# A change to a kernel

A Trainium2 kernel in Tile. Each change is traced through the code before it is run; then its result is given, and at the end why.

## The inputs

From the reference program:

~~~python
D_MODEL = 1024
BATCH = 1
SEQ = 1024
DEPTH = 1
CHUNK = 64
N_MEM = 256
MEM_HEADS = 4
MEM_HEAD_DIM = D_MODEL // MEM_HEADS
MIX_WIDTH = D_MODEL
HG_WIDTH = MIX_WIDTH // 2
HG_HEADS = 4
HG_HEAD_DIM = HG_WIDTH // HG_HEADS
SB_WIDTH = MIX_WIDTH - HG_WIDTH
SB_HEADS = 8
SB_HEAD_DIM = SB_WIDTH // SB_HEADS
SB_BLOCK = 128
D_FF = 2816
IN_COLS = 4 * HG_WIDTH + 3 * SB_WIDTH
EPS = 1e-6
kernel_name = "hybrid_hgrn2_stickbreaking_macaron_layer"
_drawn_inputs = setup_inputs
def setup_inputs(seed: int = 0) -> dict:
    key = jax.random.key(seed)
    ks = jax.random.split(key, 24)
    f32 = jnp.float32
    def w(k, shape, fan_in, gain=1.0):
        return (jax.random.normal(k, shape, f32) * (gain * fan_in ** -0.5)).astype(f32)
    def norm_gain(k, shape):
        return (1.0 + 0.02 * jax.random.normal(k, shape, f32)).astype(f32)
    return {
        "x": jax.random.normal(ks[0], (BATCH, SEQ, D_MODEL), f32),
        "mem": jax.random.normal(ks[1], (BATCH, N_MEM, D_MODEL), f32),
        "ffn1_norm": norm_gain(ks[2], (DEPTH, D_MODEL)),
        "ffn1_w_gu": w(ks[3], (DEPTH, D_MODEL, 2 * D_FF), D_MODEL),
        "ffn1_w_down": w(ks[4], (DEPTH, D_FF, D_MODEL), D_FF),
        "mix_norm": norm_gain(ks[5], (DEPTH, D_MODEL)),
        "w_in": w(ks[6], (DEPTH, D_MODEL, IN_COLS), D_MODEL),
        "hg_lb_raw": (0.5 * jax.random.normal(ks[7], (DEPTH + 1, HG_WIDTH), f32)).astype(f32),
        "hg_gnorm": norm_gain(ks[8], (DEPTH, HG_WIDTH)),
        "sb_gnorm": norm_gain(ks[9], (DEPTH, SB_WIDTH)),
        "w_out": w(ks[10], (DEPTH, MIX_WIDTH, D_MODEL), MIX_WIDTH),
        "mem_q_norm": norm_gain(ks[11], (DEPTH, D_MODEL)),
        "mem_kv_norm": norm_gain(ks[12], (DEPTH, D_MODEL)),
        "mem_w_q": w(ks[13], (DEPTH, D_MODEL, D_MODEL), D_MODEL),
        "mem_w_kv": w(ks[14], (DEPTH, D_MODEL, 2 * D_MODEL), D_MODEL),
        "mem_w_o": w(ks[15], (DEPTH, D_MODEL, D_MODEL), D_MODEL),
        "ffn2_norm": norm_gain(ks[16], (DEPTH, D_MODEL)),
        "ffn2_w_gu": w(ks[17], (DEPTH, D_MODEL, 2 * D_FF), D_MODEL),
        "ffn2_w_down": w(ks[18], (DEPTH, D_FF, D_MODEL), D_FF),
        "final_norm": norm_gain(ks[19], (D_MODEL,)),
    }
def setup_inputs(seed=0):
    import zlib
    import numpy as np
    out = dict(_drawn_inputs(seed))
    spreads = {}
    factors = {'ffn1_norm': 5.357,
     'mix_norm': 2.816,
     'hg_gnorm': 8.0,
     'sb_gnorm': 14.311,
     'mem_q_norm': 8.0,
     'mem_kv_norm': 8.0,
     'ffn2_norm': 8.0,
     'final_norm': 8.052}
    for name, (base, spread) in spreads.items():
        noise = np.random.default_rng([zlib.crc32(name.encode()), seed]).standard_normal(out[name].shape)
        drawn = base * np.exp(spread * noise) if base else spread * noise
        out[name] = __import__('jax').numpy.asarray(drawn.astype(out[name].dtype))
    for name, factor in factors.items():
        out[name] = (out[name] * factor).astype(out[name].dtype)
    return out
~~~

## The kernel

This version passes the check below.

~~~python
from contextlib import ExitStack
from itertools import chain
import concourse.bass as bass
import concourse.tile as tile
from concourse import mybir
from concourse._compat import with_exitstack
F32 = mybir.dt.float32
F32R = mybir.dt.float32r
I32 = mybir.dt.int32
U32 = mybir.dt.uint32
AF = mybir.ActivationFunctionType
ALU = mybir.AluOpType
AX = mybir.AxisListType
PSUM = bass.MemoryType.PSUM
DRAM = bass.MemoryType.DRAM
P = 128
T = 1024
D = 1024
DC = D // P
H = 512
FF = 2816
FC = FF // P
NM = 256
EPS = 1e-6
RSQRT_SEED = float(0x5F3759DF)
@with_exitstack
def hybrid_layer(ctx, tc, x, mem, ffn1_norm, ffn1_w_gu, ffn1_w_down, mix_norm, w_in, hg_lb_raw,
                 hg_gnorm, sb_gnorm, w_out, mem_q_norm, mem_kv_norm, mem_w_q, mem_w_kv, mem_w_o,
                 ffn2_norm, ffn2_w_gu, ffn2_w_down, final_norm, out):
    nc = tc.nc
    x, mem, out = x[0], mem[0], out[0]
    ffn1_w_gu, ffn1_w_down, ffn2_w_gu, ffn2_w_down = ffn1_w_gu[0], ffn1_w_down[0], ffn2_w_gu[0], ffn2_w_down[0]
    w_in, w_out, mem_w_q, mem_w_kv, mem_w_o = w_in[0], w_out[0], mem_w_q[0], mem_w_kv[0], mem_w_o[0]
    def pool(stack, name, bufs=1, space=None, side=None):
        kw = {} if space is None else {"space": space}
        if side:
            kw["side"] = side
        return stack.enter_context(tc.tile_pool(name=name, bufs=bufs, reuse_waits="tile", **kw))
    const = pool(ctx, "const")
    small = pool(ctx, "small")
    wraw = pool(ctx, "wraw", 2)
    mw = pool(ctx, "mw", 3)
    xp = pool(ctx, "xp")
    hp = pool(ctx, "hp")
    dram = pool(ctx, "spill", 1, DRAM)
    accp = pool(ctx, "accp")
    mixc = ctx.enter_context(ExitStack())
    maskp = pool(mixc, "maskp", 1, side="right")
    ident = const.tile([P, P], F32, name="ident")
    nc.gpsimd.memset(ident, 0.0)
    nc.gpsimd.affine_select(out=ident, in_=ident, compare_op=ALU.not_equal, fill=1.0, base=0,
                            pattern=[[-1, P]], channel_multiplier=1)
    GF1, GMIX, GMQ, GMKV, GF2, GFIN, GHG, GSB, GLB = 0, 8, 16, 24, 32, 40, 48, 52, 56
    NG = 64
    G = const.tile([P, NG], F32, name="G")
    lb = const.tile([P, 4], F32, name="lb")
    oml = const.tile([P, 4], F32, name="oml")
    gains = [(GF1, ffn1_norm[0]), (GMIX, mix_norm[0]), (GMQ, mem_q_norm[0]), (GMKV, mem_kv_norm[0]),
             (GF2, ffn2_norm[0]), (GFIN, final_norm), (GHG, hg_gnorm[0]), (GSB, sb_gnorm[0]), (GLB, hg_lb_raw[0]),
             (GLB + 4, hg_lb_raw[1])]
    def load_gain(eng, grow, r0, v):
        n = v.shape[0] // P
        eng.dma_start(out=grow[r0:r0 + n, :], in_=v.rearrange("(a p) -> a p", p=P))
    def split(pl, tag, src, shape=None, eng=None, bufs=None, ends="hl"):
        shape = shape or [P, src.shape[-1]]
        hi, lo = (pl.tile(shape, F32R, name=tag + end, bufs=bufs) for end in ends)
        nc.scalar.activation(hi, src, AF.Copy)
        (eng or nc.vector).tensor_tensor(lo, src, hi.bitcast(F32), op=ALU.subtract)
        return hi, lo
    def load_cols(pl, w, cols, width=P, k0=0, kn=DC, eng=None):
        n = len(cols) * width
        raw = wraw.tile([P, kn, n], F32, name="wraw")
        wv = w.rearrange("(k p) c -> p k c", p=P)
        for i, c0 in enumerate(cols):
            nc.sync.dma_start(out=raw[:, :, i * width:(i + 1) * width], in_=wv[:, k0:k0 + kn, c0:c0 + width])
        return split(pl, "w", raw, [P, kn, n], eng)
    def load_rows(pl, w, r0, tag="w", eng=None):
        raw = wraw.tile([P, D], F32, name="wraw")
        nc.sync.dma_start(out=raw, in_=w[r0:r0 + P, :])
        return split(pl, tag, raw, [P, D], eng)
    def mm3(ps, lhs, rhs, start, stop):
        (lh, ll), (rh, rl) = lhs, rhs
        nc.tensor.matmul(ps, lh, rh, start=start, stop=False)
        nc.tensor.matmul(ps, lh, rl, start=False, stop=False)
        nc.tensor.matmul(ps, ll, rh, start=False, stop=stop)
    def proj_steps(ps, unit, h, order=range(DC)):
        wh, wl = unit
        for n, k in enumerate(order):
            mm3(ps, (wh[:, k, :], wl[:, k, :]), h[k], n == 0, n == DC - 1)
            yield
    def proj(ps, unit, h, order=range(DC)):
        for _ in proj_steps(ps, unit, h, order):
            pass
    def interleave(main, steps, fill, units):
        done = 0
        for i, _ in enumerate(main):
            while done < (i + 1) * units // steps:
                done += 1
                next(fill, None)
        for _ in fill:
            pass
    def rsqrt(ss, n, scale, keep=""):
        ms = small.tile([P, n], F32, name=f"ms{n}")
        y = small.tile([P, n], F32, name=f"y{n}{keep}", bufs=1 if keep else 3)
        u = small.tile([P, n], F32, name=f"u{n}")
        b = small.tile([P, n], I32, name=f"b{n}")
        nc.vector.tensor_scalar(ms, ss, scale, EPS, op0=ALU.mult, op1=ALU.add)
        nc.vector.tensor_scalar(b, ms.bitcast(I32), 1, None, op0=ALU.logical_shift_right)
        nc.vector.tensor_scalar(y.bitcast(I32), b, -1.0, RSQRT_SEED, op0=ALU.mult, op1=ALU.add)
        for _ in range(3):
            nc.vector.tensor_tensor(u, y, y, op=ALU.mult)
            nc.vector.scalar_tensor_tensor(u, u, -0.5, ms, op0=ALU.mult, op1=ALU.mult)
            nc.vector.scalar_tensor_tensor(y, u, 1.5, y, op0=ALU.add, op1=ALU.mult)
        return y
    xT = {}
    def arrive(c, hf, g0, sqp, acc, lift=True):
        sq = (accp if hf else sqp).tile([P, H], F32, name="sqa") if hf not in acc else sqp.tile([P, H], F32, name="sq", bufs=2)
        nc.scalar.activation(sq, xT[c, hf], AF.Square)
        if hf in acc:
            nc.gpsimd.tensor_tensor(acc[hf], acc[hf], sq, op=ALU.add)
        else:
            acc[hf] = sq
        if lift:
            lift_chunk(c, hf, g0)
    def lift_chunk(c, hf, g0):
        g = G[:, g0 + c:g0 + c + 1]
        hi = hp.tile([P, H], F32R, name=f"hh{c}_{hf}")
        lo = hp.tile([P, H], F32R, name=f"hl{c}_{hf}")
        nc.scalar.activation(hi, xT[c, hf], AF.Copy, scale=g)
        nc.vector.scalar_tensor_tensor(lo, xT[c, hf], g, hi.bitcast(F32), op0=ALU.mult, op1=ALU.subtract)
        hT[hf][c] = (hi, lo)
    def inv_rms(hf, acc, psn, tag):
        ps = psn.tile([P, H], F32, name=tag)
        for t in range(4):
            nc.tensor.matmul(ps[:, t:t + 1], acc[hf][:, t * P:(t + 1) * P], ones, start=True, stop=True)
        return rsqrt(ps[:, 0:4], 4, 1.0 / D, f"h{hf}")
    def spread(y, psn, tag, rp, name):
        ps = psn.tile([P, H], F32, name=tag)
        for t in range(4):
            nc.tensor.matmul(ps[:, t * P:(t + 1) * P], y[:, t:t + 1].broadcast_to([P, P]), ident,
                             start=True, stop=True)
        rs = rp.tile([P, H], F32, name=name)
        nc.scalar.activation(rs, ps, AF.Copy)
        return rs
    hT = [[None] * DC, [None] * DC]
    f1 = ctx.enter_context(ExitStack())
    f1_pools = pool(f1, "wd", 3), pool(f1, "psg", 4, PSUM)
    frp = pool(f1, "frp", 1, side="right")
    rs1, first = [None, None], []
    with ExitStack() as st:
        io = pool(st, "io", 1)
        ps0 = pool(st, "ps0", 3, PSUM)
        psn = pool(st, "psn0", 1, PSUM, "right")
        grow = io.tile([DC, P], F32, name="grow0")
        load_gain(nc.sync, grow, *gains[0])
        first.append(load_cols(mw, ffn1_w_gu, [0], eng=None))
        tok = [io.tile([P, D], F32, name=f"xt{i}") for i in range(8)]
        for i in range(8):
            nc.sync.dma_start(out=tok[i], in_=x[i * P:(i + 1) * P, :])
        gp = psn.tile([P, H], F32, name="nm")
        nc.tensor.transpose(gp[:, 0:DC], grow, ident[0:DC, 0:DC])
        nc.vector.tensor_copy(G[:, 0:DC], gp[:, 0:DC])
        lifts = []
        for hf in range(2):
            for c in range(DC):
                ps = ps0.tile([P, H], F32, name="tp")
                for i in range(4):
                    nc.tensor.transpose(ps[:, i * P:(i + 1) * P], tok[4 * hf + i][:, c * P:(c + 1) * P], ident)
                g = G[:, GF1 + c:GF1 + c + 1]
                hi = hp.tile([P, H], F32R, name=f"hh{c}_{hf}")
                lo = hp.tile([P, H], F32R, name=f"hl{c}_{hf}")
                lifted = nc.scalar.activation(hi, ps, AF.Copy, scale=g)
                nc.vector.scalar_tensor_tensor(lo, ps, g, hi.bitcast(F32), op0=ALU.mult, op1=ALU.subtract)
                hT[hf][c] = (hi, lo)
                xT[c, hf] = xp.tile([P, H], F32, name=f"x{c}_{hf}")
                if c % 3:
                    nc.vector.tensor_copy(xT[c, hf], ps)
                else:
                    nc.scalar.activation(xT[c, hf], ps, AF.Copy)
            if hf == 0:
                first.append(load_cols(mw, ffn1_w_gu, [FF], eng=nc.gpsimd))
            else:
                first.append(load_rows(f1_pools[0], ffn1_w_down, 0, "d", eng=nc.gpsimd))
            lifts.append(lifted.ins)
        for hf in range(2):
            ss = small.tile([P, 4], F32, name="ss4", bufs=2)
            for i in range(4):
                junk = io.tile([P, D], F32, name="xsc", bufs=2)
                with tc.issue_after(lifts[hf]):
                    nc.scalar.activation(junk, tok[4 * hf + i], AF.Square, accum_out=ss[:, i:i + 1])
            rs1[hf] = spread(rsqrt(ss, 4, 1.0 / D), psn, "nm", frp, f"fr{hf}")
        grow = io.tile([NG, P], F32, name="grow")
        nc.gpsimd.memset(grow, 0.0)
        for r0, v in gains[1:]:
            load_gain(nc.gpsimd, grow, r0, v)
        gp = psn.tile([P, H], F32, name="nm")
        nc.tensor.transpose(gp[:, 0:NG], grow, ident[0:NG, 0:NG])
        nc.vector.tensor_copy(G[:, DC:NG], gp[:, DC:NG])
        ones = const.tile([P, 1], F32, name="ones")
        nc.gpsimd.memset(ones, 1.0)
        halves = const.tile([P, 2], F32, name="halves")
        nc.gpsimd.memset(halves, 0.0)
        nc.gpsimd.memset(halves[0:64, 0:1], 1.0)
        nc.gpsimd.memset(halves[64:128, 1:2], 1.0)
        swap = maskp.tile([P, P], F32R, name="swap")
        nc.scalar.activation(swap[:, 0:64], ident[:, 64:128], AF.Copy)
        nc.scalar.activation(swap[:, 64:128], ident[:, 0:64], AF.Copy)
        masks = {}
        for m in (1, 2, 4, 8, 16):
            mk = maskp.tile([P, P // 2], F32, name=f"mask{m}")
            nc.gpsimd.memset(mk, 1.0)
            nb = P // (2 * m)
            nc.gpsimd.affine_select(out=mk, in_=mk, compare_op=ALU.is_ge, fill=0.0, base=0,
                                    pattern=[[-2 * m, nb], [0, m]], channel_multiplier=1)
            nc.gpsimd.affine_select(out=mk, in_=mk, compare_op=ALU.is_ge, fill=0.0, base=m - 1,
                                    pattern=[[2 * m, nb], [0, m]], channel_multiplier=-1)
            masks[m] = mk
    def lower_bound(after):
        mx = small.tile([P, 4], F32, name="lbm")
        e0 = small.tile([P, 8], F32, name="lbe")
        nc.vector.tensor_tensor(mx, G[:, GLB:GLB + 4], G[:, GLB + 4:GLB + 8], op=ALU.max)
        for r in range(2):
            nc.vector.tensor_tensor(e0[:, 4 * r:4 * r + 4], G[:, GLB + 4 * r:GLB + 4 * r + 4], mx, op=ALU.subtract)
        with tc.issue_after(after):
            nc.scalar.activation(e0, e0, AF.Exp)
        nc.vector.tensor_tensor(mx, e0[:, 0:4], e0[:, 4:8], op=ALU.add)
        nc.vector.reciprocal(mx, mx)
        nc.vector.tensor_tensor(lb, e0[:, 0:4], mx, op=ALU.mult)
        nc.vector.tensor_scalar(oml, lb, -1.0, 1.0, op0=ALU.mult, op1=ALU.add)
    ms = {}
    def normalise_memory(psp, tag, ap):
        for k in "hl":
            ms[k] = dram.tile([P, DC, 2, P], F32, name=f"ms{k}")
        for i in range(2):
            mt = wraw.tile([P, D], F32, name="wraw")
            nc.sync.dma_start(out=mt, in_=mem[i * P:(i + 1) * P, :])
            ss = small.tile([P, 2], F32, name="mss", bufs=2)
            for b in range(2):
                junk = psp.tile([P, H], F32, name=tag)
                nc.scalar.activation(junk, mt[:, b * H:(b + 1) * H], AF.Square, accum_out=ss[:, b:b + 1])
            nc.vector.tensor_tensor(ss[:, 0:1], ss[:, 0:1], ss[:, 1:2], op=ALU.add)
            nc.vector.tensor_scalar(mt, mt, rsqrt(ss[:, 0:1], 1, 1.0 / D), None, op0=ALU.mult)
            for b in range(2):
                ps = psp.tile([P, H], F32, name=tag)
                hi, lo = (ap.tile([P, H], F32R, name=n) for n in ("a0h", "a0l"))
                for c in range(4):
                    nc.tensor.transpose(ps[:, c * P:(c + 1) * P], mt[:, (4 * b + c) * P:(4 * b + c + 1) * P], ident)
                for c in range(4):
                    g = G[:, GMKV + 4 * b + c:GMKV + 4 * b + c + 1]
                    cols = slice(c * P, (c + 1) * P)
                    nc.scalar.activation(hi[:, cols], ps[:, cols], AF.Copy, scale=g)
                    nc.vector.scalar_tensor_tensor(lo[:, cols], ps[:, cols], g, hi[:, cols].bitcast(F32),
                                                   op0=ALU.mult, op1=ALU.subtract)
                for k, t in (("h", hi), ("l", lo)):
                    nc.sync.dma_start(out=ms[k][:, 4 * b:4 * b + 4, i, :],
                                      in_=t.bitcast(F32).rearrange("p (c t) -> p c t", c=4))
            yield
    def add_rows_steps(psd, group, rows, hf, scale, done=None):
        for d in range(DC):
            ps = psd.tile([P, H], F32, name="dn")
            for n, (a, w) in enumerate(zip(group, rows)):
                wsl = (w[0][:, d * P:(d + 1) * P], w[1][:, d * P:(d + 1) * P])
                mm3(ps, wsl, a, n == 0, n == len(group) - 1)
                yield
            nc.vector.scalar_tensor_tensor(xT[d, hf], ps, scale, xT[d, hf], op0=ALU.mult, op1=ALU.add)
            if done:
                done(d, hf)
    def add_rows(*args):
        for _ in add_rows_steps(*args):
            pass
    def swiglu(rs, w_gu, w_down, pools, done, tail, first=None, late=None):
        dp, psg = pools
        with ExitStack() as st:
            ap = pool(st, "af", 4)
            sc = pool(st, "fsc", 2)
            sqp = pool(st, "fsq", 1)
            psd = pool(st, "psd", 3, PSUM)
            psn = pool(st, "psnf", 1, PSUM, "right")
            acc = {}
            group = []
            for c in range(FC):
                if c == 0 and first:
                    gate, up, down = first
                else:
                    eng = nc.gpsimd if first and c == 1 else None
                    gate = load_cols(mw, w_gu, [c * P], eng=eng)
                    up = load_cols(mw, w_gu, [FF + c * P], eng=eng)
                    down = load_rows(dp, w_down, c * P, "d", eng=eng)
                act = []
                for hf in range(2):
                    ps = psg.tile([P, H], F32, name="gu")
                    proj(ps, gate, hT[hf])
                    if late and (c, hf) == (0, 1):
                        late(psn, "nm")
                    s = sc.tile([P, H], F32, name="s")
                    nc.vector.tensor_tensor(s, ps, rs[hf], op=ALU.mult)
                    silu = nc.scalar.activation(s, s, AF.Silu)
                    if first and (c, hf) == (8, 0):
                        lower_bound(silu.ins)
                    nc.gpsimd.tensor_tensor(s, s, rs[hf], op=ALU.mult)
                    act.append(s)
                if first and c == 10:
                    side = normalise_memory(psg, "gu", ap)
                if first and c >= 10:
                    next(side, None)
                a = []
                for hf in range(2):
                    ps = psg.tile([P, H], F32, name="gu")
                    proj(ps, up, hT[hf])
                    nc.vector.tensor_tensor(act[hf], act[hf], ps, op=ALU.mult)
                    a.append(split(ap, f"a{hf}", act[hf], [P, H]))
                group.append((a, down))
                if len(group) == 2:
                    last = c == FC - 1
                    for hf in range(2):
                        def finished(d, hf):
                            done(d, hf, sqp, acc)
                            if (d, hf) == (3, 1):
                                tail(0, acc, psn, psg, ap)
                        add_rows(psd, [g[0][hf] for g in group], [g[1] for g in group], hf, 0.5, finished if last else None)
                    group = []
            return tail(1, acc, psn, psg, ap)
    ys, rs = [None, None], [None, None]
    def to_mixers(hf, acc, psn, psg, ap):
        for c in range(DC):
            xs[c, hf] = dram.tile([P, H], F32, name=f"xs{c}_{hf}")
            nc.sync.dma_start(out=xs[c, hf], in_=xT[c, hf])
        def scales(psn, tag):
            ys[hf] = inv_rms(hf, acc, psn, tag)
            rs[hf] = spread(ys[hf], psn, tag, xp, f"x3_{hf}")
        return scales if hf else scales(psn, "nm")
    xs = {}
    late = swiglu(rs1, ffn1_w_gu, ffn1_w_down, f1_pools, lambda d, hf, sqp, acc: arrive(d, hf, GMIX, sqp, acc), to_mixers, first)
    f1.close()
    mixed = {}
    def head_rms(psp, tag, sq, pair, dim):
        n = 2 if pair else 1
        ps = psp.tile([P, H], F32, name=tag)
        for t in range(4):
            nc.tensor.matmul(ps[:, n * t:n * (t + 1)], sq[:, t * P:(t + 1) * P], halves if pair else ones,
                             start=True, stop=True)
        y = rsqrt(ps[:, 0:4 * n], 4 * n, 1.0 / dim)
        yield
        yield
        bc = psp.tile([P, H], F32, name=tag)
        for t in range(4):
            for e in range(n):
                w = P // n
                nc.tensor.matmul(bc[e * w:(e + 1) * w, t * P:(t + 1) * P],
                                 y[:, n * t + e:n * t + e + 1].broadcast_to([P, w]), ident, start=True, stop=True)
        yield
        return bc
    def sb_proj(p, r):
        for n, c0 in (("q", 2048 + P * p), ("k", 2560 + P * p)):
            unit = load_cols(mw, w_in, [c0])
            for hf in range(2):
                ps = psa.tile([P, H], F32, name="acc")
                yield from proj_steps(ps, unit, hT[hf])
                nc.vector.tensor_tensor(ps, ps, rs[hf], op=ALU.mult)
                pair = [sbk.tile([P, H], F32R, name=f"s{n}{hf}{e}") for e in range(2)]
                for e, t in enumerate(pair):
                    own, other = (slice(64 * i, 64 * i + 64) for i in (e, 1 - e))
                    nc.scalar.activation(t[own, :], ps[own, :], AF.Copy)
                    if n == "q":
                        nc.vector.tensor_tensor(t[other, :], ps[own, :], t[own, :].bitcast(F32), op=ALU.subtract)
                    else:
                        nc.scalar.activation(t[other, :], ps[own, :], AF.Copy)
                if n == "k":
                    lo = accp.tile([P, H], F32R, name="sqa") if hf else sbp.tile([P, H], F32R, name="skl")
                    for e, t in enumerate(pair):
                        own = slice(64 * e, 64 * e + 64)
                        nc.vector.tensor_tensor(lo[own, :], ps[own, :], t[own, :].bitcast(F32), op=ALU.subtract)
                    r["kl", hf] = lo
                r[n, hf] = pair
        units = [load_cols(mw, w_in, [3072 + P * p, 1024 + P * p], k0=k0, kn=4) for k0 in (0, 4)]
        for jj in range(4):
            ps = psa.tile([P, 2, 2 * P], F32, name="acc")
            for q in range(2):
                t0 = (2 * jj + q) % 4 * P
                hh = hT[jj // 2]
                for k in range(DC):
                    wh, wl = units[k // 4]
                    lhs = (hh[k][0][:, t0:t0 + P], hh[k][1][:, t0:t0 + P])
                    mm3(ps[:, q, :], lhs, (wh[:, k % 4, :], wl[:, k % 4, :]), k == 0, k == DC - 1)
                    if k % 2:
                        yield
            v = sbk.tile([P, 2, 2 * P], F32R, name=("v0h", "v0l", "v1h", "v1l")[jj])
            iv = hgp.tile([P, 2, P], F32, name=f"i{jj}")
            for q in range(2):
                y = ys[jj // 2][:, (2 * jj + q) % 4:(2 * jj + q) % 4 + 1]
                vh = v[:, q, :].rearrange("p (a b) -> p a b", b=64)[:, 0::3, :]
                vl = v[:, q, :].rearrange("p (a b) -> p a b", b=64)[:, 1:3, :]
                src = ps[:, q, 0:P].rearrange("p (e r) -> p e r", e=2)
                nc.scalar.activation(vh, src, AF.Copy, scale=y)
                nc.vector.scalar_tensor_tensor(vl, src, y, vh.bitcast(F32), op0=ALU.mult, op1=ALU.subtract)
                nc.scalar.activation(iv[:, q, :], ps[:, q, P:2 * P], AF.Copy, scale=y)
            r["v", jj] = v
            r["i", jj] = iv
    SB_PROJ_UNITS = 64
    nb_ = [0]
    def b_tile(p):
        nb_[0] += 1
        n = nb_[0] % 6
        if n < 4 or p == 3:
            return sbp.tile([P, H], F32, name="b", bufs=4)
        return xp.tile([P, H], F32, name=("x7_0", "x7_1")[n - 4])
    def sb_attend(p, r):
        groups = [(hf, e, g) for hf in range(2) for e in range(2) for g in (2 * hf, 2 * hf + 1)]
        w = {}
        halfway = {}
        later = []
        def z_steps(hf, e, g):
            rows = slice(64 * e, 64 * e + 64)
            for t in (2 * g, 2 * g + 1):
                width = (t + 1) * P
                carry = None
                qs = slice(t % 4 * P, t % 4 * P + P)
                q = r["q", t // 4][e]
                for s0 in ((0,) if width <= H else (H, 0)):
                    n = min(width - s0, H)
                    nn = max(n, 2 * P)
                    k, kl = r["k", s0 // H][e], r["kl", s0 // H]
                    z = psz.tile([P, H], F32, name="z")
                    nc.tensor.matmul(z[:, 0:nn], q[:, qs], k[:, 0:nn], start=True, stop=False)
                    nc.tensor.matmul(z[:, 0:nn], q[rows, qs], kl[rows, 0:nn], start=False, stop=True)
                    om = sbp.tile([P, H], F32, name="om", bufs=2)
                    b = b_tile(p)
                    nc.scalar.activation(om[:, 0:n], z[:, 0:n], AF.Sigmoid, scale=-0.125)
                    nc.scalar.activation(b[:, 0:n], z[:, 0:n], AF.Sigmoid, scale=0.125)
                    if carry is None:
                        dg = slice(n - P, n)
                        for a, fill in ((om, 1.0), (b, 0.0)):
                            nc.gpsimd.affine_select(out=a[:, dg], in_=a[:, dg], compare_op=ALU.is_gt, fill=fill,
                                                    base=0, pattern=[[-1, P]], channel_multiplier=1)
                    rev = om[:, n - 1::-1]
                    nc.vector.tensor_tensor_scan(rev, rev, rev, 1.0 if carry is None else carry,
                                                 op0=ALU.mult, op1=ALU.bypass)
                    nc.vector.tensor_tensor(b[:, 0:n - 1], b[:, 0:n - 1], om[:, 1:n], op=ALU.mult)
                    if carry is not None:
                        nc.vector.tensor_tensor(b[:, n - 1:n], b[:, n - 1:n], carry, op=ALU.mult)
                    carry = om[:, 0:1]
                    w[hf, e, t, s0 // H] = b
                    yield
        def turn(hf, e, g, jj):
            diag = jj == g
            tr = pst.tile([P, H], F32, name="tr")
            offs = {2 * jj: 2 * P if diag else 0, 2 * jj + 1: 0 if diag else 2 * P}
            for j in (2 * jj, 2 * jj + 1):
                for t in (2 * g, 2 * g + 1):
                    if j > t:
                        continue
                    c0 = offs[j] + (t % 2) * P
                    nc.tensor.transpose(tr[:, c0:c0 + P], w[hf, e, t, j // 4][:, j % 4 * P:j % 4 * P + P], ident)
            lo = P if diag else 0
            wh = sbk.tile([P, H], F32R, name="wh", bufs=2)
            wl = sbk.tile([P, H], F32R, name="wl", bufs=2)
            if diag:
                nc.gpsimd.memset(wh[:, 0:P].bitcast(F32), 0.0)
                nc.gpsimd.memset(wl[:, 0:P].bitcast(F32), 0.0)
            nc.scalar.activation(wh[:, lo:H], tr[:, lo:H], AF.Copy)
            nc.vector.tensor_tensor(wl[:, lo:H], tr[:, lo:H], wh[:, lo:H].bitcast(F32), op=ALU.subtract)
            return wh, wl, offs
        def values(hf, e, g, jj, turned):
            wh, wl, offs = turned
            for j in (2 * jj, 2 * jj + 1):
                ws = slice(offs[j], offs[j] + 2 * P)
                vv = r["v", jj][:, j % 2, e * P:(e + 1) * P]
                oo = halfway[hf, e][:, g % 2 * 2 * P:(g % 2 + 1) * 2 * P]
                nc.tensor.matmul(oo, vv, wh[:, ws], start=j == 0 and g % 2 == 0, stop=False, skip_group_check=True)
                nc.tensor.matmul(oo, vv, wl[:, ws], start=False, stop=False, skip_group_check=True)
        def finish_head(hf, e):
            o = halfway[hf, e]
            rows = slice(64 * e, 64 * e + 64)
            other = slice(64 - 64 * e, 128 - 64 * e)
            low = sbk.tile([P, H], F32R, name="wh", bufs=2)
            nc.scalar.activation(low[other, :], o[other, :], AF.Copy)
            yield
            nc.tensor.matmul(o, swap[other, :], low[other, :], start=False, stop=True, skip_group_check=True)
            if e == 0:
                halfway["sq", hf] = msc.tile([P, H], F32, name="sq")
                halfway["ob", hf] = xp.tile([P, H], F32, name=f"x{4 + p}_{hf}")
            sq, ob = halfway["sq", hf], halfway["ob", hf]
            nc.scalar.activation(sq[rows, :], o[rows, :], AF.Square)
            nc.scalar.activation(ob[rows, :], o[rows, :], AF.Copy, scale=G[rows, GSB + p:GSB + p + 1])
            yield
            if e == 1:
                bc = yield from head_rms(pst, "tr", sq, True, 64)
                mixed[4 + p, hf] = ob
                nc.vector.tensor_tensor(ob, ob, bc, op=ALU.mult)
        yield from z_steps(*groups[0])
        for i, (hf, e, g) in enumerate(groups):
            if g % 2 == 0:
                halfway[hf, e] = None
            nxt = z_steps(*groups[i + 1]) if i + 1 < len(groups) else iter(())
            turned = {}
            for jj in range(g + 2):
                if jj <= g:
                    turned[jj] = turn(hf, e, g, jj)
                    for l in later:
                        next(l, None)
                    yield
                    if next(nxt, 1) is None:
                        yield
                if jj >= 1:
                    if halfway[hf, e] is None:
                        for l in later:
                            for _ in l:
                                yield
                        later = []
                        halfway[hf, e] = pso.tile([P, H], F32, name="so")
                    values(hf, e, g, jj - 1, turned[jj - 1])
                    yield
            yield from nxt
            if g % 2:
                later.append(finish_head(hf, e))
        for l in later:
            yield from l
    SB_STEPS = 80
    def hg_proj(n, r):
        uq, uf, ug = [load_cols(mw, w_in, [c0 + P * n]) for c0 in (0, 512, 1536)]
        for hf in range(2):
            ps = psa.tile([P, H], F32, name="acc")
            yield from proj_steps(ps, uq, hT[hf])
            r["hq", hf] = hgp.tile([P, H], F32, name="hq", bufs=2)
            nc.vector.tensor_tensor(r["hq", hf], ps, rs[hf], op=ALU.mult)
        for hf in range(2):
            ps = psa.tile([P, H], F32, name="acc")
            yield from proj_steps(ps, uf, hT[hf])
            f = hgp.tile([P, H], F32, name="hf", bufs=2)
            k = hgp.tile([P, H], F32, name="hk", bufs=2)
            nc.vector.tensor_tensor(f, ps, rs[hf], op=ALU.mult)
            nc.scalar.activation(f, f, AF.Sigmoid)
            nc.vector.tensor_scalar(f, f, oml[:, n:n + 1], lb[:, n:n + 1], op0=ALU.mult, op1=ALU.add)
            nc.vector.tensor_scalar(k, f, -1.0, 1.0, op0=ALU.mult, op1=ALU.add)
            r["hf", hf], r["hk", hf] = f, k
        for hf in range(2):
            ps = psa.tile([P, H], F32, name="acc")
            yield from proj_steps(ps, ug, hT[hf], (2, 3, 0, 1, 4, 5, 6, 7))
            gs = hgp.tile([P, H], F32, name="hg", bufs=2)
            sg = hgp.tile([P, H], F32, name="hA", bufs=2)
            nc.vector.tensor_tensor(gs, ps, rs[hf], op=ALU.mult)
            nc.scalar.activation(sg, gs, AF.Sigmoid)
            nc.vector.scalar_tensor_tensor(gs, sg, G[:, GHG + n:GHG + n + 1], gs, op0=ALU.mult, op1=ALU.mult)
            r["hg", hf] = gs
    HG_PROJ_UNITS = 48
    def hg_attend(n, r):
        sl = [slice(j * P, (j + 1) * P) for j in range(4)]
        A, tots = {}, {}
        def scores(hf):
            a = psz.tile([P, H], F32, name="z")
            k, q = r["hk", hf], r["hq", hf]
            for j in range(4):
                nc.tensor.matmul(a[:, sl[j]], k[:, sl[j]], q[:, sl[j]], start=True, stop=True)
            return a.rearrange("p (j t) -> p j t", j=4)
        def pair_scores(hf, m):
            a = psz.tile([P, H], F32, name="z")
            nb = P // (2 * m)
            k = r["hk", hf]
            if m >= 32:
                for b in range(nb):
                    rows = slice(2 * m * b, 2 * m * b + m)
                    for j in range(4):
                        k0 = j * P + 2 * m * b
                        nc.tensor.matmul(a[rows, j * m:(j + 1) * m], k[:, k0:k0 + m], r["hq", hf][:, k0 + m:k0 + 2 * m],
                                         start=True, stop=True)
                    nc.scalar.activation(A[hf][rows, :, 2 * m * b + m:2 * m * (b + 1)],
                                         a[rows, 0:4 * m].rearrange("p (j t) -> p j t", j=4), AF.Copy)
                return
            q = r["hq", hf].rearrange("p (j b h r) -> p j b h r", j=4, h=2, r=m)[:, :, :, 1, :]
            for j in range(4):
                nc.tensor.matmul(a[:, j * 64:(j + 1) * 64], k[:, sl[j]], q[:, j], start=True, stop=True)
            dst = A[hf].rearrange("p j (b h r) -> p j b h r", h=2, r=m)[:, :, :, 1, :]
            src = a[:, 0:4 * 64].rearrange("p (j b r) -> p j b r", j=4, r=m)
            mk = masks[m].bitcast(U32).unsqueeze(1).broadcast_to([P, 4, 64]).rearrange("p j (b r) -> p j b r", r=m)
            nc.vector.copy_predicated(dst, mk, src)
        for hf in range(2):
            A[hf] = hgp.tile([P, 4, P], F32, name="hA", bufs=2)
            a = scores(hf)
            q, f = r["hq", hf], r["hf", hf]
            nc.vector.tensor_tensor(A[hf], a, ident.unsqueeze(1).broadcast_to([P, 4, P]), op=ALU.mult)
            nc.vector.tensor_tensor(q, q, f, op=ALU.mult)
            tots[hf] = f
            yield
        for m in (1, 2, 4, 8, 16, 32, 64):
            for hf in range(2):
                nb = H // (2 * m)
                tv = tots[hf].rearrange("p (b h) -> p b h", h=2)
                qv = r["hq", hf].rearrange("p (b h r) -> p b h r", h=2, r=m)[:, :, 1, :]
                kv = r["hk", hf].rearrange("p (b h r) -> p b h r", h=2, r=m)[:, :, 0, :]
                pair_scores(hf, m)
                nc.vector.tensor_tensor(qv, qv, tv[:, :, 0:1].broadcast_to([P, nb, m]), op=ALU.mult)
                nc.vector.tensor_tensor(kv, kv, tv[:, :, 1:2].broadcast_to([P, nb, m]), op=ALU.mult)
                nt = r["hf", hf][:, 0:nb]
                nc.vector.tensor_tensor(nt, tv[:, :, 0], tv[:, :, 1], op=ALU.mult)
                tots[hf] = nt
                yield
        for hf in range(2):
            k = r["hk", hf]
            kt = psz.tile([P, H], F32, name="z")
            for j in range(4):
                nc.tensor.transpose(kt[:, sl[j]], k[:, sl[j]], ident)
            nc.scalar.activation(k, kt, AF.Copy)
            yield
        state = None
        later = []
        for hf in range(2):
            o = pso.tile([P, H], F32, name="so")
            ds = psz.tile([P, H], F32, name="z")
            k, q = r["hk", hf], r["hq", hf]
            for j in range(4):
                iv = r["i", 2 * hf + j // 2][:, j % 2, :]
                nc.tensor.matmul(ds[:, sl[j]], k[:, sl[j]], iv, start=True, stop=True)
                nc.tensor.matmul(o[:, sl[j]], iv, A[hf][:, j, :], start=True, stop=state is None)
                if state is not None:
                    nc.tensor.matmul(o[:, sl[j]], state, q[:, sl[j]], start=False, stop=True)
                ns = hgp.tile([P, P], F32, name="S", bufs=2)
                if state is None:
                    nc.vector.tensor_copy(ns, ds[:, sl[j]])
                else:
                    nc.vector.scalar_tensor_tensor(ns, state, tots[hf][:, j:j + 1], ds[:, sl[j]], op0=ALU.mult, op1=ALU.add)
                state = ns
                for l in later:
                    next(l, None)
                yield
            def post(hf, o):
                sq = msc.tile([P, H], F32, name="sq")
                nc.scalar.activation(sq, o, AF.Square)
                g = r["hg", hf]
                nc.vector.tensor_tensor(g, o, g, op=ALU.mult)
                yield
                bc = yield from head_rms(pst, "tr", sq, False, P)
                mixed[n, hf] = xp.tile([P, H], F32, name=f"x{n}_{hf}")
                nc.vector.tensor_tensor(mixed[n, hf], g, bc, op=ALU.mult)
            later.append(post(hf, o))
        for l in later:
            yield from l
    HG_STEPS = 30
    kT, vm = {}, {}
    mT = []
    def load_memory():
        pair = []
        for k in "hl":
            tiles = []
            for j in range(4):
                t = hp.tile([P, H], F32R, name=f"h{k}{2 + j % 2}_{j // 2}")
                nc.sync.dma_start(out=t.bitcast(F32).rearrange("p (c i t) -> p c i t", c=2, i=2), in_=ms[k][:, 2 * j:2 * j + 2])
                tiles.append(t)
            pair.append(tiles)
        mT.extend(tuple(t[c // 2][:, c % 2 * NM:(c % 2 + 1) * NM] for t in pair) for c in range(DC))
    def memory():
        for c in range(0, DC, 2):
            ps = psa.tile([P, 2, NM], F32, name="acc")
            for i in range(2):
                unit = load_cols(mw, mem_w_kv, [(c + i) * P])
                yield from proj_steps(ps[:, i, :], unit, mT)
            kT[c // 2] = split(sbk, ("sq0", "sq1", "sk0", "sk1")[c // 2], ps, [P, 2, NM], ends="01")
        for c in range(4):
            units = [load_cols(mw, mem_w_kv, [D + c * NM], width=NM, k0=k0, kn=4) for k0 in (0, 4)]
            ps = psa.tile([P, 2, NM], F32, name="acc")
            for i in range(2):
                for k in range(DC):
                    wh, wl = units[k // 4]
                    hi, lo = (t[:, i * P:(i + 1) * P] for t in mT[k])
                    mm3(ps[:, i, :], (hi, lo), (wh[:, k % 4, :], wl[:, k % 4, :]), k == 0, k == DC - 1)
                    yield
            vm[c] = split(sbk, ("v0", "v1", "w", "w")[c], ps, [P, 2, NM], bufs=2 if c > 1 else None)
    KV_UNITS = 128
    mh_ = [[None] * DC, [None] * DC]
    def regroup(c, hf, eng=nc.vector):
        hi = hp.tile([P, H], F32R, name=f"hh{c}_{hf}")
        lo = hp.tile([P, H], F32R, name=f"hl{c}_{hf}")
        nc.scalar.activation(hi, mixed[c, hf], AF.Copy)
        eng.tensor_tensor(lo, mixed[c, hf], hi.bitcast(F32), op=ALU.subtract)
        mh_[hf][c] = (hi, lo)
        xT[c, hf] = xp.tile([P, H], F32, name=f"x{c}_{hf}")
        nc.sync.dma_start(out=xT[c, hf], in_=xs[c, hf])
    with ExitStack() as st:
        hgp = pool(st, "hgp", 1, side="right")
        msc = pool(st, "msc", 1, side="right")
        psa = pool(st, "psa", 3, PSUM)
        psz = pool(st, "psz", 2, PSUM)
        pst = pool(st, "pst", 2, PSUM)
        pso = pool(st, "pso", 1, PSUM)
        kvs = ctx.enter_context(ExitStack())
        sbk = pool(kvs, "sbk", 1)
        sbp = pool(st, "sbp", 1)
        r = {}
        for i, _ in enumerate(sb_proj(0, r)):
            if i == 6:
                late(pst, "tr")
        for p in range(4):
            if p < 3:
                interleave(sb_attend(p, r), SB_STEPS, hg_proj(p, r), HG_PROJ_UNITS)
                nr = {}
                interleave(hg_attend(p, r), HG_STEPS, sb_proj(p + 1, nr), SB_PROJ_UNITS)
                r = nr
            else:
                interleave(sb_attend(p, r), SB_STEPS, hg_proj(p, r), HG_PROJ_UNITS)
                load_memory()
        for c in (4, 0, 5, 1, 6, 7):
            for hf in range(2):
                regroup(c, hf, nc.gpsimd)
        interleave(hg_attend(3, r), HG_STEPS, memory(), KV_UNITS)
    mixc.close()
    order = (4, 0, 5, 1, 6, 7, 2, 3)
    crp = pool(ctx, "crp", 1, side="right")
    with ExitStack() as st:
        sqp = pool(st, "osq", 1)
        psa = pool(st, "psw", 4, PSUM)
        psn = pool(st, "psnw", 1, PSUM, "right")
        ahead = [load_cols(mw, w_out, [d * P]) for d in range(2)]
        for c in (2, 3):
            for hf in range(2):
                regroup(c, hf)
        acc = {}
        def scales(hf, psn, tag):
            rs[hf] = spread(inv_rms(hf, acc, psn, tag), psn, tag, crp, f"rs{hf}")
        for ds_ in ((0, 1), (2, 3, 4), (5, 6, 7)):
            units = []
            for hf in range(2):
                for n, d in enumerate(ds_):
                    if hf == 0:
                        units.append(ahead[d] if d < 2 else load_cols(mw, w_out, [d * P]))
                    ps = psa.tile([P, H], F32, name="wo")
                    proj(ps, units[n], mh_[hf], order)
                    nc.vector.tensor_tensor(xT[d, hf], xT[d, hf], ps, op=ALU.add)
                    arrive(d, hf, GMQ, sqp, acc, False)
                    if (d, hf) == (5, 1):
                        scales(0, psn, "nm")
                if ds_[-1] == DC - 1:
                    for c in range(DC):
                        lift_chunk(c, hf, GMQ)
    with ExitStack() as st:
        wr = pool(st, "wr", 1)
        psq = pool(st, "psq", 2, PSUM)
        pss = pool(st, "pss", 2, PSUM)
        psp = pool(st, "psp", 2, PSUM)
        psd = pool(st, "psdc", 2, PSUM)
        cs = st.enter_context(ExitStack())
        cp = pool(cs, "cp", 2)
        fp = pool(cs, "fp", 7)
        uq, rows, q, ov = {}, {}, {}, {}
        acc2 = {}
        def scales2(hf, psn, tag):
            rs[hf] = spread(inv_rms(hf, acc2, psn, tag), psn, tag, crp, f"rs{hf}")
        class scratch:
            @staticmethod
            def tile(shape, dtype, name, bufs=None):
                return fp.tile(shape, dtype, name="fl" if name == "sq" else "fh")
        def last_done(d, hf):
            arrive(d, hf, GF2, scratch, acc2)
            if (d, hf) == (3, 1):
                scales2(0, psp, "pt")
        def q_proj(n, hf):
            if hf == 0:
                uq[n] = [load_cols(mw, mem_w_q, [(2 * n + c) * P]) for c in range(2)]
            q[n, hf] = []
            for c in range(2):
                ps = psq.tile([P, H], F32, name="q")
                yield from proj_steps(ps, uq[n][c], hT[hf])
                nc.vector.tensor_tensor(ps, ps, rs[hf], op=ALU.mult)
                q[n, hf].append(split(fp, "f", ps, [P, H]))
        def o_proj(n, hf):
            if hf == 0:
                rows[n] = [load_rows((mw, wr)[v], mem_w_o, (2 * n + v) * P) for v in range(2)]
            yield from add_rows_steps(psd, ov[n, hf], rows[n], hf, 1.0, last_done if n == 3 else None)
        def attend(n, hf):
            kh, kl = kT[n]
            vh, vl = vm[n]
            pr = {}
            def weights(t):
                sl = slice(t * P, (t + 1) * P)
                ps = pss.tile([P, NM], F32, name="s")
                for c in range(2):
                    qh, ql = q[n, hf][c]
                    mm3(ps, (qh[:, sl], ql[:, sl]), (kh[:, c, :], kl[:, c, :]), c == 0, c == 1)
                m = small.tile([P, 1], F32, name="cm", bufs=3)
                sm = small.tile([P, 1], F32, name="cs", bufs=3)
                pr[t] = cp.tile([P, NM], F32, name="p")
                nc.vector.reduce_max(m, ps, axis=AX.X)
                nc.vector.tensor_scalar(m, m, -0.0625, None, op0=ALU.mult)
                nc.scalar.activation(pr[t], ps, AF.Exp, bias=m, scale=0.0625, accum_out=sm)
                nc.vector.reciprocal(sm, sm)
                nc.vector.tensor_scalar(pr[t], pr[t], sm, None, op0=ALU.mult)
            weights(0)
            yield
            weights(1)
            yield
            pt = [psp.tile([P, H], F32, name="pt") for _ in range(2)]
            for t in range(4):
                for c in range(2):
                    nc.tensor.transpose(pt[c][:, t * P:(t + 1) * P], pr[t][:, c * P:(c + 1) * P], ident)
                yield
                if t < 2:
                    weights(t + 2)
                    yield
            pT = [split(fp, "f", pt[c], [P, H]) for c in range(2)]
            yield
            yield
            ov[n, hf] = []
            for v in range(2):
                ps = psq.tile([P, H], F32, name="q")
                vs = slice(v * P, (v + 1) * P)
                for c in range(2):
                    mm3(ps, (vh[:, c, vs], vl[:, c, vs]), pT[c], c == 0, c == 1)
                ov[n, hf].append(split(fp, "f", ps, [P, H]))
                yield
        items = [(n, hf) for n in range(4) for hf in range(2)]
        for i, _ in enumerate(q_proj(0, 0)):
            if i == 6:
                scales(1, psp, "pt")
        for i, it in enumerate(items):
            fills = []
            if i + 1 < 8:
                fills.append(q_proj(*items[i + 1]))
            if i:
                fills.append(o_proj(*items[i - 1]))
            interleave(attend(*it), 12, chain(*fills), 16 * len(fills))
        for _ in o_proj(*items[7]):
            pass
    kvs.close()
    def arrive_last(d, hf, sqp, acc):
        arrive(d, hf, None, sqp, acc, False)
        nc.scalar.activation(xT[d, hf], xT[d, hf], AF.Copy, scale=G[:, GFIN + d:GFIN + d + 1])
    def finish(hf, acc, psn, psg, ap):
        y = inv_rms(hf, acc, psn, "nm")
        for t in range(4):
            for b in range(2):
                ps = psg.tile([P, H], F32, name="gu")
                for c in range(4):
                    nc.tensor.transpose(ps[:, c * P:(c + 1) * P], xT[4 * b + c, hf][:, t * P:(t + 1) * P], ident)
                ot = ap.tile([P, H], F32, name="a0h" if b else "a0l")
                if b:
                    nc.scalar.activation(ot, ps, AF.Copy, scale=y[:, t:t + 1])
                else:
                    nc.vector.tensor_scalar(ot, ps, y[:, t:t + 1], None, op0=ALU.mult)
                nc.sync.dma_start(out=out[hf * H + t * P:hf * H + (t + 1) * P, b * H:(b + 1) * H], in_=ot)
    with ExitStack() as f2:
        f2_pools = pool(f2, "wd2", 3), pool(f2, "psg2", 4, PSUM)
        swiglu(rs, ffn2_w_gu, ffn2_w_down, f2_pools, arrive_last, finish,
               late=lambda psn, tag: scales2(1, psn, tag))
_INS = ["x", "mem", "ffn1_norm", "ffn1_w_gu", "ffn1_w_down", "mix_norm", "w_in", "hg_lb_raw", "hg_gnorm",
        "sb_gnorm", "w_out", "mem_q_norm", "mem_kv_norm", "mem_w_q", "mem_w_kv", "mem_w_o", "ffn2_norm",
        "ffn2_w_gu", "ffn2_w_down", "final_norm"]
def kernel(**inputs):
    import numpy as np
    import concourse.bacc as bacc
    from concourse.bass_utils import run_bass_kernel_spmd
    nc = bacc.Bacc("TRN2", target_bir_lowering=False, num_devices=1)
    arrays, args = {}, []
    for name in _INS:
        a = np.ascontiguousarray(inputs[name])
        arrays[f"in_{name}_dram"] = a
        args.append(nc.dram_tensor(f"in_{name}_dram", a.shape, mybir.dt.from_np(a.dtype), kind="ExternalInput").ap())
    args.append(nc.dram_tensor("out_0_dram", (1, T, D), F32, kind="ExternalOutput").ap())
    with tile.TileContext(nc) as tc:
        hybrid_layer(tc, *args)
    r = run_bass_kernel_spmd(nc, [arrays], core_ids=[0])
    return r.results[0]["out_0_dram"]
~~~

## The check

Each version is built for the chip and then run in the instruction-level simulator with its race detector on. The run must end, and the outputs must be finite and agree with the reference within bounds. A version can fail by a data race, a semaphore race, a deadlock, NaN or inf, wrong values, a read of memory that it has not written, or a refusal by the build. The simulator fills memory that was never written with NaN and refuses most reads of bytes that still belong to an earlier tile. Tile gives a tile its slot at its first write; tiles of one tag take their slots in the order in which the code first writes them, while other ready work may be reordered; a deadlock over slots is found when the kernel is built.

## Change 1, to the kernel above

~~~diff
--- before.py
+++ after.py
@@ -205,6 +205,21 @@
         swap = maskp.tile([P, P], F32R, name="swap")
         nc.scalar.activation(swap[:, 0:64], ident[:, 64:128], AF.Copy)
         nc.scalar.activation(swap[:, 64:128], ident[:, 0:64], AF.Copy)
+        own, whose = {}, {}
+        for n in (1, 2):
+            rows = 8 * n
+            sel = small.tile([16, 4, n], F32, name=f"sel{n}")
+            nc.gpsimd.memset(sel, 1.0)
+            for sign, base in ((1, 0), (-1, 1)):
+                nc.gpsimd.affine_select(out=sel[0:rows], in_=sel[0:rows], compare_op=ALU.is_ge, fill=0.0, base=base,
+                                        pattern=[[-sign * 2 * n, 4], [-sign * 2, n]], channel_multiplier=sign)
+            own[n] = maskp.tile([16, 4], F32, name=f"own{n}")
+            nc.vector.tensor_reduce(own[n][0:rows], sel[0:rows], axis=AX.X, op=ALU.add)
+            who = small.tile([16, n], F32, name=f"who{n}")
+            nc.vector.tensor_reduce(who[0:rows], sel[0:rows].rearrange("p t e -> p e t"), axis=AX.X, op=ALU.add)
+            whose[n] = maskp.tile([16, P], F32R, name=f"whose{n}")
+            nc.vector.tensor_copy(whose[n][0:rows].rearrange("p (e r) -> p e r", e=n),
+                                  who[0:rows].unsqueeze(2).broadcast_to([rows, n, P // n]))
         masks = {}
         for m in (1, 2, 4, 8, 16):
             mk = maskp.tile([P, P // 2], F32, name=f"mask{m}")
@@ -340,14 +355,20 @@
             nc.tensor.matmul(ps[:, n * t:n * (t + 1)], sq[:, t * P:(t + 1) * P], halves if pair else ones,
                              start=True, stop=True)
         y = rsqrt(ps[:, 0:4 * n], 4 * n, 1.0 / dim)
+        y2 = small.tile([P, 4 * n, 2], F32R, name=f"yy{n}", bufs=2)
+        nc.vector.tensor_copy(y2[:, :, 0], y)
+        nc.vector.tensor_tensor(y2[:, :, 1], y, y2[:, :, 0].bitcast(F32), op=ALU.subtract)
         yield
         yield
+        rows = 8 * n
+        yt = psp.tile([P, H], F32, name=tag)
+        nc.tensor.transpose(yt[0:rows, 0:P], y2.rearrange("p a b -> p (a b)").bitcast(F32), ident)
+        yd = msc.tile([16, 4, P], F32R, name="yd")
+        nc.vector.tensor_tensor(yd[0:rows], yt[0:rows, 0:P].unsqueeze(1).broadcast_to([rows, 4, P]),
+                                own[n][0:rows].unsqueeze(2).broadcast_to([rows, 4, P]), op=ALU.mult)
+        yield
         bc = psp.tile([P, H], F32, name=tag)
-        for t in range(4):
-            for e in range(n):
-                w = P // n
-                nc.tensor.matmul(bc[e * w:(e + 1) * w, t * P:(t + 1) * P],
-                                 y[:, n * t + e:n * t + e + 1].broadcast_to([P, w]), ident, start=True, stop=True)
+        nc.tensor.matmul(bc, whose[n][0:rows], yd[0:rows].rearrange("p a b -> p (a b)"), start=True, stop=True)
         yield
         return bc
     def sb_proj(p, r):
~~~

### Trace

1. Hunk by hunk.
- Hunk 1 (setup block): for n = 1, 2 it adds `sel{n}` and `who{n}` in `small`, and `own{n}` [16,4] and `whose{n}` [16,128] F32R in `maskp`. Gpsimd memset and affine_select write `sel{n}`, and vector reduces and a copy follow.
- Hunk 2 (`head_rms`): adds `yy{n}` in `small` (bufs 2), a third use of the PSUM tag passed in, `yd` [16,4,128] F32R in `msc`, and one more yield. One F32R matmul replaces 4·n F32 matmuls.

2. Is the selector right? The first affine_select keeps `p - 2n*t - 2e >= 0`, and the second keeps `1 - p + 2n*t + 2e >= 0`.
- For n=2, t=0, e=0, p is 0 or 1. For t=1, e=1, p is 6 or 7. For t=3, e=1, p is 14 or 15.
- For n=1, t=3, p is 6 or 7, inside rows=8.
- Row 2(n·t+e)+b is exactly the row that `"p a b -> p (a b)"` gives to y2[:, n·t+e, b]. The two layouts agree.

3. Do the reductions match their outputs? `own[n][0:rows]` is [rows,4], from [rows,4,n] summed over e. `who` is [rows,n], from [rows,n,4] summed over t. Each is 1.0 for one group and 0.0 elsewhere, and the accumulation output is F32. `whose` broadcasts who to [rows,n,128/n], so columns 0-63 hold e=0 and 64-127 hold e=1 for n=2. Rows 8-15 of the n=1 tiles stay unwritten in `own1` and `whose1`, and every read is sliced `[0:rows]`. No unwritten byte is read.

4. Is the product the same value as before? After the transpose yt[2a+b, c] is the hi or lo part of y[c, a]. yd[p,t,c] keeps it only where p belongs to t. bc[m, t·128+c] sums whose[p,m]·yd[p,t,c], which is hi+lo of y[c, n·t+e(m)]. The removed lines gave y[c, n·t+e] at partitions e·w onward, so the value is equal. The split into hi and lo limits the rounding error, and multiplying by 0 or 1 does not add any. Values hold.

5. Operand legality.
- The transpose takes [128, rows] with `ident` [128,128] and writes rows partitions of PSUM, 4-byte elements.
- The masking `tensor_tensor` has one PSUM input (yt) and one SBUF input (own), so the limit of one PSUM tensor that the Trainium skill's PSUM page gives is kept.
- The final matmul has K=rows, M=128 and N=512: exactly one 2 KiB bank.
- Gpsimd touches only SBUF, partitions 0-15. All operands start at partition 0.

6. Name clashes? `own` in `sb_proj` is assigned there and is local to it. `head_rms` assigns `rows` itself and reads `own`, `whose` and `msc` from the enclosing function. `msc` is bound before the first `head_rms` runs, and the later `rows = {}` comes after and affects nothing here. The names resolve.

7. PSUM slots: `pst` has 2 of tag "tr". The sequence is ps, read by rsqrt; yt, read at once by the masking; bc, held over one yield. In `sb_attend` each `turn`'s tr is copied out before `next(l)`. Two slots suffice. At the flush no turn intervenes. In `hg_attend`, post(0) now reaches the masking at its fourth next; bc follows in the final loop, before post(1) begins. No cycle of slots shows.

8. Slots of `yd` (1) and `yy` (2): yd of one head is read by the bc matmul right after the one added yield. No other `head_rms` writes yd in between: `later` holds one unfinished head in `sb_attend`, and the posts run in turn at the end of `hg_attend`. The extra yields only advance `next(fill, None)`, which tolerates exhaustion. Nothing hangs here.

9. Space in the mixer phase, where `maskp`, `hgp` and `msc` stand on the right and `sbk` and `sbp` on the left. Is there room? Bytes per partition in the version before, tiles padded to 32 B:
- const: 512+256+4·32 = 896
- small: ss4 64, ms 96, y 288 plus two kept 64, u 96, b 96, mss 64, lbm/lbe 64, cm/cs 192 = 1024
- wraw: 2·4096 = 8192
- mw: wh and wl, 3 each of 4096 = 24576
- xp: 16·2048 = 32768
- hp: 32·2048 = 65536
- accp: 2048
- maskp: swap 512 + 5·256 = 1792
- hgp: i0-i3 4096; hq, hf, hk, hg, hA 5·4096 = 20480; S 1024: 25600
- msc: 2048
- sbk: eight sq/sk 16384, four v 8192, wh/wl 8192 = 32768
- sbp: skl 2048, b 8192, om 4096 = 14336

Running sum: 896+1024 = 1920; 10112; 34688; 67456; 132992; 135040; 136832; 162432; 164480; 197248; 211584.

10. The limit: the Trainium skill's SBUF page gives 224 KiB active less 16 KiB of descriptor scratch, about 208 KiB = 212992 B. The earlier version leaves 212992 - 211584 = 1408 B.

11. What is added while all those pools are live?
- small: sel1, sel2, who1, who2 at 32 each = 128; yy1 2·32 = 64; yy2 2·64 = 128. Total 320.
- maskp: own 2·32 = 64; whose 2·512 = 1024. Total 1088.
- msc: yd 4·128·4 = 2048. A 16-partition tile still takes its bytes on all 128 partitions.

Sum 3456, giving 215040 B: 2048 B above 212992. Without yd the total would be exactly 212992.

12. Could some pool be closed and give the room back? `f1.close()` removes frp and wd before the mixers. `hgp` and `msc` are opened in the same ExitStack as `sbp`, and `kvs` stays open beyond it; `mixc.close()` comes only after that stack. `accp`'s `sqa` and xp's x7 slots are already borrowed. Everything counted is live together, so nothing offsets the excess.

13. Other phases, briefly. FFN1: 136832 + wd 24576 + frp 4096 + af 32768 + fsc 4096 + fsq 6144 = 208512, plus 1408 = 209920, fits. Memory attention: 135040 + crp 4096 + sbk 32768 + wr 8192 + cp 2048 + fp 28672 = 210816, plus 320 = 211136, fits. Only the mixer phase overflows.

14. Weighing: the arithmetic of the new broadcast, its PSUM slots and its lifetimes all hold, so no run-time fault was found. The one fault is in space: `yd`, `whose` and the small tiles need 3456 B where 1408 B remain. It is met before anything runs, on every schedule. The remaining doubt is the exact allocator limit, which the page gives only as about 208 KiB. The forecast is a refusal by the build for lack of SBUF.

Verdict before the run: the build refuses it (chance of passing: 13 in 100).

### Result

The version was refused by the build.

~~~text
ValueError: Not enough space for pool "sbp" with 14 kb per partition, max_allocated=0 in MemoryType.SB. There was 11.84375 kb per partition left
  Pool allocated at kernel.py:38
  line 878, in kernel: hybrid_layer(tc, *args)
~~~

## Trying a fix

Steps 9 to 12 found this: `sbp` asks for 14 KiB, 14336 B, and 11.84375 KiB, 12128 B, are left. The gap is 2208 B, 160 more than step 11's, so dropping `yd`'s own 2048 B falls short; `yy`, `sel` and `who` must move too.

~~~diff
--- before.py
+++ after.py
@@ -209,5 +209,5 @@
         for n in (1, 2):
             rows = 8 * n
-            sel = small.tile([16, 4, n], F32, name=f"sel{n}")
+            sel = io.tile([16, 4, n], F32, name=f"sel{n}")
             nc.gpsimd.memset(sel, 1.0)
             for sign, base in ((1, 0), (-1, 1)):
@@ -216,5 +216,5 @@
             own[n] = maskp.tile([16, 4], F32, name=f"own{n}")
             nc.vector.tensor_reduce(own[n][0:rows], sel[0:rows], axis=AX.X, op=ALU.add)
-            who = small.tile([16, n], F32, name=f"who{n}")
+            who = io.tile([16, n], F32, name=f"who{n}")
             nc.vector.tensor_reduce(who[0:rows], sel[0:rows].rearrange("p t e -> p e t"), axis=AX.X, op=ALU.add)
             whose[n] = maskp.tile([16, P], F32R, name=f"whose{n}")
@@ -356,5 +356,5 @@
                              start=True, stop=True)
         y = rsqrt(ps[:, 0:4 * n], 4 * n, 1.0 / dim)
-        y2 = small.tile([P, 4 * n, 2], F32R, name=f"yy{n}", bufs=2)
+        y2 = msc.tile([P, 4 * n, 2], F32R, name="sq")
         nc.vector.tensor_copy(y2[:, :, 0], y)
         nc.vector.tensor_tensor(y2[:, :, 1], y, y2[:, :, 0].bitcast(F32), op=ALU.subtract)
@@ -364,5 +364,5 @@
         yt = psp.tile([P, H], F32, name=tag)
         nc.tensor.transpose(yt[0:rows, 0:P], y2.rearrange("p a b -> p (a b)").bitcast(F32), ident)
-        yd = msc.tile([16, 4, P], F32R, name="yd")
+        yd = msc.tile([16, 4, P], F32R, name="sq")
         nc.vector.tensor_tensor(yd[0:rows], yt[0:rows, 0:P].unsqueeze(1).broadcast_to([rows, 4, P]),
                                 own[n][0:rows].unsqueeze(2).broadcast_to([rows, 4, P]), op=ALU.mult)
~~~

The patch returns 2048 B of `yd`, 192 B of `yy` and 128 B of setup scratch: 2368 against 2208, leaving 160. The single `sq` slot passes from squares to `y2` to `yd`; each earlier tile's last use precedes the next first write, and one head finishes before another's squares. The setup phase stays near 208704 B. The remaining risk is a hidden fault in the float32r broadcast or the `tr` slots. Chance of passing: 84 in 100.

The patched version passed the check.

The run confirms that all pools now fit and that the float32r broadcast gives right values; the patched version was not run on a chip. The patch cures the fault. The sentence before the patch that `yy`, `sel` and `who` must all move asks for too much: `yd` and `yy` alone return 2240 B, 32 B more than the gap, and moving `sel` and `who` only widens the margin to 160 B. The patch gives up the two rotating `yy` slots, so squares, `y2` and `yd` take turns in one `sq` slot. No run tested a hunk alone. `whose1`, all ones in its eight rows, is another place to save bytes.

## Why change 1 failed

All pools open together must fit in a partition, and by the allocator's rule a tile of 16 partitions reserves its bytes on all 128. That rule decides the case; the SBUF size comes from the Trainium skill's SBUF page. `sbp` itself is unchanged. Before the change none of the new tiles existed, and by the message 3456 − 2208 = 1248 B were to spare.

On a chip. The build refuses this version, so no program exists and nothing reaches a chip.

The trace in hindsight. The forecast was right, by the right cause. Steps 9 to 11 decided it, with 12 ruling out a pool that closes earlier.

Step 10, "leaves 212992 - 211584 = 1408 B": the message implies 1248 B. The added tile sizes recount correctly from the code; the 160 B lie in the assumed limit or in space that no printed line shows. So step 11's "Without yd the total would be exactly 212992" would not have meant a fit.

The result settles the doubt over the limit in step 14. The patched version supports steps 2 to 5 on layout and values, and step 7 on PSUM slots. Step 8 on the separate `yd` slot remains not run.

To carry over. When a change adds tiles to pools that are open together with nearly full ones, add up every live pool in bytes per partition, counting a tile of few partitions at its full row size, and treat a margin of a few hundred bytes as undecided.
